# A change to a kernel

A Trainium2 kernel in raw Bass. Each change is traced through the code before it is run; then its result is given, and at the end why.

## The inputs

From the reference program:

~~~python
D_MODEL = 2048
BATCH = 1
SEQ = 256
DEPTH = 2
N_META = 16
GRID_W = 64
EPS = 1e-6
NA_HEADS = 8
NA_DIM = 128
NA_WIDTH = NA_HEADS * NA_DIM
WIN_H = 8
WIN_W = 16
NA_QB = 16
NA_KSPAN = NA_QB + WIN_W
ML_HEADS = 4
ML_QK = 128
ML_V = 256
ML_QK_WIDTH = ML_HEADS * ML_QK
ML_WIDTH = ML_HEADS * ML_V
ML_CHUNK = 64
MIX_WIDTH = NA_WIDTH + ML_WIDTH
EVEN_SIZES = (NA_WIDTH, NA_WIDTH, NA_WIDTH, ML_QK_WIDTH, ML_QK_WIDTH, ML_WIDTH, ML_WIDTH, 4 * ML_HEADS)
EVEN_IN = 3 * NA_WIDTH + 2 * ML_QK_WIDTH + 2 * ML_WIDTH + 4 * ML_HEADS
GLA_HEADS = 4
GLA_DK = 256
GLA_DV = 512
GLA_KW = GLA_HEADS * GLA_DK
GLA_VW = GLA_HEADS * GLA_DV
GLA_RANK = 16
GLA_TAU = 16.0
GLA_CHUNK = 64
ODD_SIZES = (GLA_KW, GLA_KW, GLA_VW, GLA_VW, GLA_RANK, GLA_RANK)
ODD_IN = 2 * GLA_KW + 2 * GLA_VW + 2 * GLA_RANK
D_FF = 5632
CONV_W = 3
N_EVEN = (DEPTH + 1) // 2
N_ODD = DEPTH // 2
kernel_name = 'hybrid_natten_mlstm_gla_encoder'
_drawn_inputs = setup_inputs
def setup_inputs(seed: int = 0) -> dict:
    key = jax.random.key(seed)
    ks = jax.random.split(key, 24)
    nrm = lambda kk, shape, scale: jax.random.normal(kk, shape, jnp.float32) * scale
    gain = lambda kk, shape: 1.0 + nrm(kk, shape, 0.02)
    f_bias = jnp.linspace(3.0, 6.0, ML_HEADS, dtype=jnp.float32)
    zeros_h = jnp.zeros((ML_HEADS,), jnp.float32)
    gate_offset = jnp.concatenate([zeros_h, f_bias, zeros_h, f_bias])
    return {
        'x': nrm(ks[0], (BATCH, SEQ, D_MODEL), 1.0),
        'meta_tokens': nrm(ks[1], (N_META, D_MODEL), 1.0),
        'norm_mix': gain(ks[2], (DEPTH, D_MODEL)),
        'norm_ffn': gain(ks[3], (DEPTH, D_MODEL)),
        'ab_w_in': nrm(ks[4], (N_EVEN, D_MODEL, EVEN_IN), D_MODEL ** -0.5),
        'ab_gate_bias': nrm(ks[5], (N_EVEN, 4 * ML_HEADS), 0.01) + gate_offset,
        'ab_q_gain': gain(ks[6], (N_EVEN, NA_DIM)),
        'ab_k_gain': gain(ks[7], (N_EVEN, NA_DIM)),
        'ab_rel_bias': nrm(ks[8], (N_EVEN, NA_HEADS, 2 * WIN_H - 1, 2 * WIN_W - 1), 0.02),
        'ab_ml_gain': gain(ks[9], (N_EVEN, ML_WIDTH)),
        'ab_w_out': nrm(ks[10], (N_EVEN, MIX_WIDTH, D_MODEL), MIX_WIDTH ** -0.5),
        'c_w_in': nrm(ks[11], (N_ODD, D_MODEL, ODD_IN), D_MODEL ** -0.5),
        'c_gate_up': nrm(ks[12], (N_ODD, 2, GLA_RANK, GLA_KW), GLA_RANK ** -0.5),
        'c_gate_bias': nrm(ks[13], (N_ODD, 2, GLA_KW), 0.1),
        'c_head_gain': gain(ks[14], (N_ODD, GLA_VW)),
        'c_w_out': nrm(ks[15], (N_ODD, GLA_VW, D_MODEL), GLA_VW ** -0.5),
        'ffn_w_up': nrm(ks[16], (DEPTH, D_MODEL, 2 * D_FF), D_MODEL ** -0.5),
        'ffn_conv_w': nrm(ks[17], (DEPTH, CONV_W, 2 * D_FF), CONV_W ** -0.5),
        'ffn_conv_b': nrm(ks[18], (DEPTH, 2 * D_FF), 0.01),
        'ffn_w_down': nrm(ks[19], (DEPTH, D_FF, D_MODEL), D_FF ** -0.5),
    }
def setup_inputs(seed=0):
    import zlib
    import numpy as np
    out = dict(_drawn_inputs(seed))
    spreads = {}
    factors = {'ab_q_gain': 8.0,
     'ab_k_gain': 8.0,
     'ab_rel_bias': 49.058,
     'ab_ml_gain': 5.2,
     'c_gate_bias': 2.868,
     'c_head_gain': 19.691,
     'ffn_conv_b': 5.145,
     'norm_ffn': 4.345}
    for name, (base, spread) in spreads.items():
        noise = np.random.default_rng([zlib.crc32(name.encode()), seed]).standard_normal(out[name].shape)
        drawn = base * np.exp(spread * noise) if base else spread * noise
        out[name] = __import__('jax').numpy.asarray(drawn.astype(out[name].dtype))
    for name, factor in factors.items():
        out[name] = (out[name] * factor).astype(out[name].dtype)
    return out
~~~

## The kernel

This version passes the check below. Parts that the changes do not touch are left out, as marked.

~~~python
import numpy as np
import concourse.bass as bass
from concourse import mybir
from contextlib import ExitStack
F32 = mybir.dt.float32
F32R = mybir.dt.float32r
BF16 = mybir.dt.bfloat16
U16 = mybir.dt.uint16
ALU = mybir.AluOpType
ACT = mybir.ActivationFunctionType
AX = mybir.AxisListType
P = 128
# ... lines 13 to 15 left out
T = SEQ + META
# ... lines 17 to 19 left out
GRID_W, WIN_W, WIN_H, ROWS = 64, 16, 8, SEQ // 64
NA_HEADS, ML_HEADS, GLA_HEADS = 8, 4, 4
NA_UNITS = 2 * NA_HEADS
NA_SCALE = 128 ** -0.5
ML_SCALE = 128 ** -0.5
GLA_SCALE = 256 ** -0.5
# ... lines 26 to 29 left out
RANK = 16
NEG = -1.0e30
AB_COLS, C_COLS = 48 * P, 48 * P
GATES, LRS = 16, 2 * RANK
V_MIX, V_FFN, V_ML, V_GLA, V_QG, V_KG, V_GB = 0, 32, 64, 72, 88, 89, 90
V_N = 106
# ... lines 36 to 40 left out
    def link(self, ins):
        ins.then_inc(self.sem, 1)
        self.n += 1
        self.eng.wait_ge(self.sem, self.off + self.n)
# ... lines 45 to 55 left out
def build(nc, x, meta_tokens, norm_mix, norm_ffn, ab_w_in, ab_gate_bias, ab_q_gain, ab_k_gain,
# ... lines 57 to 87 left out
    G = {g["name"]: g for g in gemms}
# ... lines 89 to 93 left out
    for g, before in zip(gemms[1:], gemms):
# ... lines 95 to 99 left out
    with ctx:
        place = {"at": 16512}
        def sb(name, shape, dt=F32, at=None):
            size = int(np.prod(shape[1:])) * (2 if dt in (BF16, U16) else 4)
            if at is None:
                at = place["at"]
                place["at"] = (at + size + 31) // 32 * 32
            assert at + size <= 229344, (name, at, size)
            return nc.alloc_sbuf_tensor_at(name, shape, dt, offset=at)
# ... lines 109 to 114 left out
        ident = sb("ident", [P, P])
        ones = sb("ones", [P, P])
        vec = sb("vec", [P, V_N])
# ... lines 118 to 120 left out
        tail = sb("tail", [P, T])
        gate_b = sb("gate_b", [GATES, 1])
        eps = sb("eps", [P, 3])
# ... lines 124 to 126 left out
        TB = T * 4
        GE = 48 * T + 3 * D
        proj_all = sb("proj_all", [P, GE + 8 * T], at=zone)
# ... lines 130 to 136 stand in the diff
        row_m = sb("row_m", [ML_HEADS, 2, T], at=M + 8 * TB)
        ml_x = sb("ml_x", [P, 2, T], at=M + 2 * TB)
        ml_p = sb("ml_p", [P, 2, T], at=M + 4 * TB)
# ... lines 140 to 142 left out
        tail_hi = sb("tail_hi", [P, KT, LRS], F32R, at=M + 5 * TB)
        tail_lo = sb("tail_lo", [P, KT, LRS], F32R, at=M + 5 * TB + KT * LRS * 4)
        e_sq = sb("e_sq", [P, 2, T], at=M)
# ... lines 146 to 152 stand in the diff
        q_rev = sb("q_rev", [P, NA_HEADS, 2 * P], at=zone + 24 * TB)
        sq2 = sb("sq2", [P, 2, 2, T], at=M + 2 * TB)
        rt2 = sb("rt2", [P, 2, T], at=M + 10 * TB)
# ... lines 156 to 158 left out
        bias = sb("bias", [P, 4, T], at=zone + 44 * TB)
# ... lines 160 to 182 left out
        ps = ctx.enter_context(nc.psum_tensor("ps", [P, 8, 512], F32))
        pm = [ps[:, 4 + b, :] for b in range(4)]
        names = {}
        def S(name):
            if name not in names:
                names[name] = ctx.enter_context(nc.semaphore(name))
            return names[name]
        landed = [S(f"weights_landed{j}") for j in range(4)]
        all_sems = """const_done gain_in param_in conv_in tail_in c_tail_in meta_in gup_in hi_done split_done used bank_free u_ready conv_mid gates_done
            silu_done mid_done mid_split act_chain dve_chain pool_chain xT_done h_dve h_act par_done par_evac
            sq_ready sq_added ss_ready rt_ready rs_ready x_hi act_ready n_ready tail_high tail_split tail_done tail_evac
            vt_done vt_copied qk_sq qk_ss qk_rt qk_ready rq_rt bias_ready
# ... lines 195 to 201 stand in the diff
            S(n)
        def bcast(ap, n, at=1):
# ... lines 204 to 263 left out
            return sum((len(v) if isinstance(v, tuple) else 1) for q, v in table.items() if q < t)
# ... lines 265 to 289 stand in the diff
        def cb(hd, d):
# ... lines 291 to 299 left out
        def _(sp):
            def fetch(g, i, s, wait=True):
# ... lines 302 to 313 left out
                dst = raw[:, s % 4, 0:kc * 256].rearrange("p (k c) -> p k c", k=kc)
# ... lines 315 to 334 left out
        def _(pool):
            chain = Chain(pool, S("pool_chain"))
            g_ = nc.gpsimd
# ... lines 338 to 342 left out
            g_.memset(v_tok[:, 0, 1024:2048], 0.0).then_inc(S("pads"), 1)
            chain.link(g_.memset(strip[:, :, :], 0.0))
            for d in range(2):
                sgn = 1 - 2 * d
# ... lines 347 to 352 stand in the diff
            pool.wait_ge(S("ml_cols"), 1)
            g_.memset(ml_ptm[:, :], 0.0).then_inc(S("pads"), 1)
            for hd in range(ML_HEADS):
                pool.wait_ge(S("po_sq"), hd + 1)
                g_.tensor_tensor(e_sq[:, 0, :], e_sq[:, 0, :], e_sq[:, 1, :], ALU.add).then_inc(S("po_sum"), 1)
            pool.wait_ge(S("ml_made"), 8)
            g_.memset(v_tok[:, 0, 0:1024], 0.0)
            g_.memset(pt_m[:, :, :], 0.0).then_inc(S("pads"), 1)
# ... lines 361 to 396 left out
                g_.tensor_tensor(a[:, 0, :], a[:, 0, :], a[:, 1, :], ALU.add).then_inc(S("po_sum"), 1)
        @block.scalar
        def _(act):
# ... lines 400 to 432 left out
            def evac(g, i, grp):
# ... lines 434 to 440 left out
                for m in range(2):
                    mt = i * 2 + (grp * FT + g["f0"] + m)
                    ins = A(acc[:, grp, m, o0:T], un[:, grp, m, o0:T], ACT.Identity,
                            bias=conv[:, g["layer"], 3, bass.ds(mt, 1)], scale=conv[:, g["layer"], 1, bass.ds(mt, 1)])
# ... lines 445 to 448 left out
            def gemm(g, first=None, beside=None, last_beside=None, late=LATE):
                def body(i, nxt, ni, side=None, late=None):
                    for s in range(8):
                        if side:
                            advance(side)
                        if s + 3 < 8:
                            if not (late and s < g.get("ahead", 0)):
                                hi(g, i, s + 3)
                        elif nxt:
                            hi(nxt, ni, s + 3 - 8)
                        if late:
                            if s in late:
                                evac(g, i, late[s])
                        elif s % g["gs"] == g["gs"] - 1:
                            evac(g, i, s // g["gs"])
                last, start = g["iters"] - 1, 0
                if first:
                    body(0, g, 1, first, late)
                    finish(first)
                    start = 1
                if beside:
                    for i in range(start, last):
                        body(i, g, i + 1, beside)
                else:
                    with act.Fori(start, last) as i:
                        body(i, g, i + 1)
                body(last, g["next"], 0, beside or last_beside)
            def norm_high(n, k):
                v0 = NORM_V[n]
                if n:
                    act.wait_ge(S("bank_free"), 2 + G[NORM_BEFORE[n]]["gr0"] + k // 2 + 1)
                A(act_hi[:, k, :, :], parted(h[:, k, :]), ACT.Copy, scale=vec[:, v0 + k:v0 + k + 1]).then_inc(S("x_hi"), 1)
            def square(q):
                A(sq[:, 4 * q:4 * q + 4, :], h[:, 4 * q:4 * q + 4, :], ACT.Square).then_inc(S("sq_ready"), 1)
            def norm_early(n):
                for k in range(0, NORM_EARLY[n], 2):
# ... lines 485 to 491 stand in the diff
            def norm(n):
                g = G[NORM_BEFORE[n]]
                act.wait_ge(S("used"), 8 * (g["it0"] + g["iters"]))
# ... lines 495 to 511 stand in the diff
                        act.wait_ge(S("tail_in"), 32)
# ... lines 513 to 519 stand in the diff
                    for j in range(2):
                        act.dma_start(gup[RANK * j:RANK * (j + 1), j, :], c_gate_up[0, j]).then_inc(S("gup_in"), 16)
                yield
                act.wait_ge(S("ss_ready"), n + 1)
                A(rstd[:, :], pm[0][:, 0:T], ACT.Sqrt, bias=eps[:, 0:1], scale=1.0 / D).then_inc(S("rt_ready"), 1)
                yield
                if n == 0:
                    yield
                    act.wait_ge(S("par_done"), 2)
                    flat = conv[:, :, :, :].rearrange("p a b c -> p (a b c)")
                    A(flat[:, 0:440], pm[2][:, 0:440], ACT.Copy)
                    A(flat[:, 440:704], pm[3][:, 0:264], ACT.Copy)
                    A(vec[:, V_FFN:V_N], pm[3][:, 264 + V_FFN:264 + V_N], ACT.Copy).then_inc(S("par_evac"), 1)
                    yield
# ... lines 534 to 540 stand in the diff
            def load_bias(n):
                hd, qt = n // 2, n % 2
                if n >= 4:
                    act.wait_ge(S("na_biased"), n - 3)
                for rr in range(2):
                    r = 2 * qt + 1 - rr
                    dst = bias[64 * rr:64 * rr + 64, n % 4, META:T].rearrange("p (r c) -> p r c", r=ROWS)
                    off = ab_rel_bias.offset + hd * 15 * 31 + (WIN_H - 1 - r) * 31 + (WIN_W - 1) - (GRID_W - 1)
                    act.dma_start(dst, bass.AP(ab_rel_bias.tensor, off, [[1, GRID_W], [31, ROWS], [1, GRID_W]])).then_inc(S(f"bias_in{n % 4}"), 16)
            def even():
                M_ = ML_HEADS
                for t in range(EVEN_TICKS):
                    for n, b in EVEN_VT.get(t - 1, ()):
# ... lines 554 to 569 stand in the diff
                          ACT.Copy).then_inc(S("ml_colc"), 1)
                    hd = at_tick(t, CB0 + 1, 1, M_)
                    if hd is not None:
# ... lines 573 to 575 left out
                        ins.then_inc(S("ml_cbk"), 1)
                    u = at_tick(t, MIX0 + 3, UNIT, 3 * M_)
                    if u is not None:
                        t0, tn = TILES[u % 3]
                        act.wait_ge(S("ml_ptdone"), u + 1)
# ... lines 581 to 590 stand in the diff
                        act.wait_ge(S("ml_stored"), hd + 1)
# ... lines 592 to 606 stand in the diff
                        act.wait_ge(S("ml_x_done"), u + 1)
                        A(ml_x[0:tn, :, :], ml_x[0:tn, :, :], ACT.Exp).then_inc(S("ml_w_done"), 1)
                    if t - 2 in QK_AT:
# ... lines 610 to 613 left out
                        A(rt2[:, k % 2, :], pm[2][:, 0:T], ACT.Sqrt, bias=eps[:, 0:1], scale=1.0 / P).then_inc(S("qk_rt"), 1)
                    if t in QK_AT:
                        k = QK_AT[t]
                        if k == 0:
                            act.wait_ge(S("ml_used"), 3 * M_)
                        if k >= 2:
                            act.wait_ge(S("qk_ss"), k - 1)
                        act.wait_ge(S("bank_free"), 2 + G["na_in"]["gr0"] + 4 + k // 2 + 1)
# ... lines 622 to 685 left out
            A(vec[:, 0:V_FFN], ps[:, 2, 0:V_FFN], ACT.Copy).then_inc(S("par_evac"), 1)
            act.wait_ge(S("par_evac"), 1)
            def first_high(p):
                act.wait_ge(S("xT_done"), 2 * p + 2)
                for k in (2 * p, 2 * p + 1):
                    A(act_hi[:, k, :, :], parted(ps[:, PAIR_BANK[p] + k % 2, 0:T]), ACT.Copy,
                      scale=vec[:, V_MIX + k:V_MIX + k + 1]).then_inc(S("x_hi"), 1)
            def first_weights(q):
                act.wait_ge(landed[q], 16)
                A(w_hi[:, q, :], raw[:, q, :], ACT.Copy).then_inc(S("hi_done"), 1)
            def fill_odd(p):
                act.wait_ge(S("act_ready"), 2 * p + 2)
                b = PAIR_BANK[p]
                A(h[:, 2 * p:2 * p + 2, :], ps[:, b:b + 2, 0:T], ACT.Copy).then_inc(S("h_act"), 1)
            first_weights(0)
            for p in range(KT // 2):
                first_high(p)
                if p in (1, 3, 5):
# ... lines 704 to 713 stand in the diff
            gemm(G["na_out"], last_beside=norm_early(1))
# ... lines 715 to 724 left out
            def decays():
                def decay_of(q):
                    act.wait_ge(S("gu_min"), q + 1)
                    b2 = bc[:, q % 2, 2 * (q // 2):2 * (q // 2) + 2, :]
                    A(b2, b2, ACT.Exp, scale=1.0 / GLA_TAU).then_inc(S("b_done"), 1)
# ... lines 730 to 748 left out
            def gla():
                act.wait_ge(S("bank_free"), 2 + G["v_in"]["gr0"])
                for t in range(GL_TICKS):
# ... lines 752 to 769 left out
                    if t - 1 in SUMMED:
                        hd = SUMMED[t - 1]
                        act.wait_ge(S("po_ss"), 4 + hd + 1)
                        A(bc[:, 0, 2 * hd, Q0:T], pm[2 + hd % 2][:, Q0:T], ACT.Sqrt, bias=eps[:, 1:2],
                          scale=1.0 / (512 * GLA_SCALE ** 2)).then_inc(S("po_rt"), 1)
# ... lines 775 to 819 left out
        def _(dve):
# ... lines 821 to 828 left out
            dve.sem_inc(S("bank_free"), 2)
# ... lines 830 to 845 left out
                    V.tensor_tensor(hh, banks, hh, ALU.add).then_inc(S("bank_free"), 1)
# ... lines 847 to 852 left out
                    V.tensor_tensor(ntmp[:, 2 * (gi % 2):2 * (gi % 2) + 2, :], banks, rs, ALU.mult).then_inc(S("bank_free"), 1)
# ... lines 854 to 856 left out
                    V.tensor_tensor(o, banks, rs, ALU.mult).then_inc(S("bank_free"), 1)
# ... lines 858 to 863 left out
                dve.sem_inc(S("bank_free"), 1)
# ... lines 865 to 895 left out
            def gemm(g, first=None, beside=None, last_beside=None, late=LATE):
                per = 7 if g["evac"] == "conv" else g["ng"] if g.get("wide") else 0
                def body(i, nxt, ni, side=None, late=None):
                    for s in range(8):
                        if side:
                            advance(side)
                        if s + 3 < 8:
                            if not (late and s < g.get("ahead", 0)):
                                lo(g, i, s + 3)
                        elif nxt:
                            lo(nxt, ni, s + 3 - 8)
                        if late:
                            if s in late:
                                evac(g, i, late[s])
                        elif s % g["gs"] == g["gs"] - 1:
                            evac(g, i, s // g["gs"])
                last, start = g["iters"] - 1, 0
                if first:
                    body(0, g, 1, first, late)
                    finish(first)
                    start = 1
                if beside:
                    for i in range(start, last):
                        body(i, g, i + 1, beside)
                else:
                    n0 = chain.n
                    with dve.Fori(start, last) as i:
                        chain.enter(i - start, per)
                        body(i, g, i + 1)
                    assert chain.n - n0 == per, (chain.n - n0, per)
                    chain.leave(last - start, per)
                body(last, g["next"], 0, beside or last_beside)
            def norm_low(n, k):
                v0, base = NORM_V[n], NORM_READY[n]
                dve.wait_ge(S("x_hi"), base + k + 1)
                V.scalar_tensor_tensor(act_lo[:, k, :, :], parted(h[:, k, :]), vec[:, v0 + k:v0 + k + 1], act_hi[:, k, :, :].bitcast(F32),
                                       ALU.mult, ALU.subtract).then_inc(S("act_ready"), 1)
            def norm_early(n):
                for k in range(0, NORM_EARLY[n], 2):
# ... lines 935 to 941 stand in the diff
                    yield
# ... lines 943 to 945 left out
            def sum_squares(n, q):
                added = S("sq_added")
                if q < 4:
                    dve.wait_ge(S("sq_ready"), 4 * n + q + 1)
                    V.tensor_tensor(sq[:, 0:4, :], sq[:, 0:4, :], sq[:, 4 * q:4 * q + 4, :], ALU.add).then_inc(added, 1)
                else:
                    w = 2 if q == 4 else 1
                    V.tensor_tensor(sq[:, 0:w, :], sq[:, 0:w, :], sq[:, w:2 * w, :], ALU.add).then_inc(added, 1)
                dve.wait_ge(added, 5 * n + q)
            def norm_side(n):
                soon = n in SOON
                for t in range(5 if soon else 6):
                    if 2 - soon <= t < 5 - 2 * soon:
                        sum_squares(n, t - 1 + 2 * soon)
# ... lines 960 to 966 stand in the diff
                                        ALU.subtract).then_inc(S("tail_split"), 1)
                    yield
                dve.wait_ge(S("rt_ready"), n + 1)
                V.reciprocal(rstd[:, :], rstd[:, :]).then_inc(S("rs_ready"), 1)
                dve.wait_ge(S("rs_ready"), n + 1)
                yield
                if n in (0, 2):
                    w = GATES if n == 0 else LRS
                    dve.wait_ge(S("tail_done"), n // 2 + 1)
                    ins = V.tensor_tensor(tail[0:w, :], pm[1][0:w, 0:T], rstd[0:w, :], ALU.mult)
                    if n == 0:
                        link(ins)
                        ins = V.tensor_scalar(tail[0:w, :], tail[0:w, :], gate_b[:, :], None, ALU.add)
                    ins.then_inc(S("tail_evac"), 1)
                    yield
            def turn(ap, d):
                return ap[:, d, ::-1] if d else ap[:, d, :]
# ... lines 984 to 1031 left out
            def soft_a(n):
# ... lines 1033 to 1036 left out
                V.scalar_tensor_tensor(na_s[:, n % 2, :], pm[n % 2][:, 0:T], col[:, 32 + n:33 + n], bias[:, n % 4, :],
                                       ALU.mult, ALU.add).then_inc(S("na_biased"), 1)
                dve.wait_ge(S("na_biased"), n + 1)
                V.tensor_reduce(col[:, n % 2:n % 2 + 1], na_s[:, n % 2, :], AX.X, ALU.max, negate=True).then_inc(S("na_max"), 1)
            def soft_b(n):
# ... lines 1042 to 1044 left out
                V.tensor_scalar(na_p[:, n % 2, :], na_p[:, n % 2, :], c, None, ALU.mult).then_inc(S("na_norm"), 1)
            def low(hd):
                dve.wait_ge(S("x_hi"), 24 + hd + 1)
                V.tensor_tensor(act_lo[:, 8 + hd, :, :], parted(ntmp[:, hd % 4, :]), act_hi[:, 8 + hd, :, :].bitcast(F32),
                                ALU.subtract).then_inc(S("act_ready"), 1)
# ... lines 1050 to 1065 stand in the diff
                        dve.wait_ge(S("ml_colc"), 1)
                        dve.wait_ge(S("mask_done"), 2)
                    u = at_tick(t, MIX0 + 1, UNIT, 3 * ML_HEADS)
                    if u is not None:
                        mix_p(u)
# ... lines 1071 to 1084 stand in the diff
                    if t - 3 in QK_AT:
                        normed_k(QK_AT[t - 3])
                    if t == RQ0 + 1:
# ... lines 1088 to 1095 left out
                    for k in Y_SPLIT.get(t, ()):
                        dve.wait_ge(S("x_hi"), KT + k + 1)
                        V.tensor_tensor(act_lo[:, k, :, :], parted(y_ml[:, k, :]), act_hi[:, k, :, :].bitcast(F32),
                                        ALU.subtract).then_inc(S("act_ready"), 1)
# ... lines 1100 to 1102 left out
            def decays():
                for q in range(8):
# ... lines 1105 to 1109 left out
                    V.scalar_tensor_tensor(b2, b2, 0.0, ge[:, :, :], ALU.min, ALU.subtract).then_inc(S("gu_min"), 1)
                    yield
            def gates_side():
                dve.wait_ge(S("act_ready"), NORM_READY[2] + KT)
                V.memset(proj[:, 0:8, 0:Q0], 0.0)
                V.memset(gup[:, :, :], 0.0).then_inc(S("gup_in"), 1)
# ... lines 1116 to 1122 stand in the diff
                    if i:
                        dve.wait_ge(S("gl_up"), steps.index((hd, i - 1)) + 1)
                    a = [bc[:, d, 2 * hd:2 * hd + 2, :] for d in range(2)]
                    lq, lk, rq, rk = left_of(hd, "q"), left_of(hd, "k"), right_of(hd, "q"), right_of(hd, "k")
                    if i == 0:
# ... lines 1128 to 1131 left out
                        V.tensor_tensor(lq, lq, a[1], ALU.mult).then_inc(S("gl_up"), 1)
# ... lines 1133 to 1194 left out
            def make(k):
# ... lines 1196 to 1202 left out
                V.tensor_tensor(o, o, proj[:, 32 + k, Q0:T], ALU.mult).then_inc(S("n_ready"), 1)
            def low_gla(k):
                dve.wait_ge(S("x_hi"), 64 + k + 1)
                V.tensor_tensor(act_lo[:, k, :, Q0 // 2:], parted(o_tile(k)[:, Q0:T]), act_hi[:, k, :, Q0 // 2:].bitcast(F32),
                                ALU.subtract).then_inc(S("act_ready"), 1)
            def first_low(p):
                for k in (2 * p, 2 * p + 1):
                    dve.wait_ge(S("x_hi"), k + 1)
                    V.scalar_tensor_tensor(act_lo[:, k, :, :], parted(ps[:, PAIR_BANK[p] + k % 2, 0:T]), vec[:, V_MIX + k:V_MIX + k + 1],
                                           act_hi[:, k, :, :].bitcast(F32), ALU.mult, ALU.subtract).then_inc(S("act_ready"), 1)
            lo(gemms[0], 0, 0)
            for p in range(KT // 2):
                first_low(p)
                if p in (1, 3, 5):
                    lo(gemms[0], 0, (p + 1) // 2)
# ... lines 1218 to 1226 stand in the diff
            gemm(G["na_out"], last_beside=norm_early(1))
# ... lines 1228 to 1250 left out
        def _(pe):
            mm = nc.tensor.matmul
# ... lines 1253 to 1322 left out
            def norm_side(n):
                for t in range(4 if n in SOON else 5):
                    yield
                if n == 0:
                    pe.wait_ge(S("h_dve"), 4)
                    pe.wait_ge(S("h_act"), 4)
                pe.wait_ge(S("sq_added"), 5 * n + 5)
                mm(pm[0][:, 0:T], ones[:, :], sq[:, 0, :], start=True, stop=True).then_inc(S("ss_ready"), 1)
                yield
                if n in (0, 2):
                    w = GATES if n == 0 else LRS
                    pe.wait_ge(S("tail_split"), n // 2 + 1)
                    for k in range(KT):
                        xh, xl = (x_[:, k, :, :].rearrange("p a b -> p b a") for x_ in (act_hi, act_lo))
                        mm(pm[1][0:w, 0:T], tail_hi[:, k, 0:w], xh, start=(k == 0), stop=False)
                        mm(pm[1][0:w, 0:T], tail_hi[:, k, 0:w], xl, start=False, stop=False)
                        ins = mm(pm[1][0:w, 0:T], tail_lo[:, k, 0:w], xh, start=False, stop=(k == KT - 1))
                    ins.then_inc(S("tail_done"), 1)
                    yield
                if n == 0:
                    pe.wait_ge(S("conv_in"), 16 * 8)
                    for j in range(8):
                        b = pm[2] if j < 5 else pm[3]
                        ins = tr(b[:, 88 * (j % 5):88 * (j % 5 + 1)], stage[0:88, j, :], ident[0:88, 0:88])
                    pe.wait_ge(S("param_in"), 16 * 6)
                    ins = tr(pm[3][:, 264:264 + V_N], stage[0:V_N, 8, :], ident[0:V_N, 0:V_N])
                    ins.then_inc(S("par_done"), 1)
                    yield
            def vt(n, src, b):
                tr(pm[b][0:META, 2 * P:3 * P], src[:, 0:META], ident[:, :])
                tr(pm[b][:, 0:P], src[:, META:META + P], ident[:, :])
                tr(pm[b][:, P:2 * P], src[:, META + P:T], ident[:, :]).then_inc(S("vt_done"), 1)
            def weigh(o, v0, ptt, ptm):
                mm(o, v_tok[:, 0, v0:v0 + P], ptm, start=True, stop=False)
                mm(o, v_tok[:, 1, v0:v0 + P], ptt[:, 0, :], start=False, stop=False)
                return mm(o, v_tok[:, 2, v0:v0 + P], ptt[:, 1, :], start=False, stop=True)
            def even():
                gr = G["na_in"]["gr0"]
                for t in range(EVEN_TICKS):
# ... lines 1362 to 1370 stand in the diff
                            for d in range(2):
                                for q, row in enumerate((row_m, row_f)):
# ... lines 1373 to 1376 left out
                    if hd is not None:
                        if hd == 0:
                            pe.wait_ge(S("sel_done"), 1)
                            pe.wait_ge(S("ml_c"), 1)
                            pe.wait_ge(S("ml_colc"), 1)
                        else:
                            pe.wait_ge(S("ml_cbk"), hd)
                        for d in range(2):
                            ins = mm(pm[d][:, 0:T], selrow[:, hd, :], row_c[:, d, :], start=True, stop=True)
                        ins.then_inc(S("ml_cb"), 1)
                    u = at_tick(t, MIX0, UNIT, 3 * ML_HEADS)
# ... lines 1388 to 1400 stand in the diff
                        else:
                            pe.wait_ge(S("po_rt"), hd)
                        for e in range(2):
                            ins = weigh(pm[e][:, 0:T], 1024 + hd * 256 + e * P, ml_ptt, ml_ptm[:, :])
                        ins.then_inc(S("ml_pv"), 1)
                    u = at_tick(t, MIX0 + 2, UNIT, 3 * ML_HEADS)
                    if u is not None:
                        tn = TILES[u % 3][1]
                        pe.wait_ge(S("ml_pn"), u + 1)
                        if u >= 1:
                            pe.wait_ge(S("ml_ptcopied"), u)
                        b = pm[3]
# ... lines 1413 to 1419 stand in the diff
                    if t - 1 in QK_AT:
                        k = QK_AT[t - 1]
# ... lines 1422 to 1424 left out
                        else:
                            pe.wait_ge(S("ml_ptcopied"), 3 * ML_HEADS)
                        mm(pm[2][:, 0:T], ones[:, :], sq2[:, k % 2, 1, :], start=True, stop=True)
                        for tt, (t0, tn) in enumerate(TILES):
                            x_ = sq2[:, k % 2, 0, t0:t0 + tn]
                            c = k if tt == 0 else 8 + 2 * k + tt - 1
                            ins = mm(pm[3][0:tn, c:c + 1], x_, ones[:, 0:1], start=True, stop=True)
# ... lines 1432 to 1448 stand in the diff
                        pe.wait_ge(S("rq_rt"), 1)
                        for hd in range(NA_HEADS):
                            ins = mm(pm[3][0:META, META * hd:META * (hd + 1)], proj[:, hd, 0:META], proj[:, 8 + hd, 0:META], start=True, stop=True)
# ... lines 1452 to 1457 left out
                    if t in NA_AT:
# ... lines 1459 to 1461 left out
                        if n < 2:
                            pe.wait_ge(S("vt_copied"), 10)
# ... lines 1464 to 1562 left out
            tr(ps[:, 2, 0:V_FFN], stage[0:V_FFN, 8, :], ident[0:V_FFN, 0:V_FFN]).then_inc(S("par_done"), 1)
# ... lines 1564 to 1570 stand in the diff
            gemm(G["na_out"])
# ... lines 1572 to 1624 left out
~~~

## The check

Each version is built for the chip and then run in the instruction-level simulator with its race detector on. The run must end, and the outputs must be finite and agree with the reference within bounds. A version can fail by a data race, a semaphore race, a deadlock, NaN or inf, wrong values, a read of memory that it has not written, or a refusal by the build. The simulator fills memory that was never written with NaN and refuses most reads of bytes that still belong to an earlier tile.

## Change 1, to the kernel above

~~~diff
--- before.py
+++ after.py
@@ -130,7 +130,7 @@
         proj = proj_all[:, 0:48 * T].rearrange("p (k t) -> p k t", t=T)
         v_tok = sb("v_tok", [P, 3, D], at=zone + 48 * TB)
         M = zone + 48 * TB + 3 * D * 4
-        row_c = sb("row_c", [ML_HEADS, 2, T], at=M)
+        row_c = sb("row_c", [P, 2, T], at=M)
         row_f = sb("row_f", [ML_HEADS, 2, T], at=M + 2 * TB)
         row_l = sb("row_l", [ML_HEADS, 2, T], at=M + 4 * TB)
         row_b = sb("row_b", [ML_HEADS, 2, T], at=M + 6 * TB)
@@ -146,7 +146,7 @@
         e_rr = sb("e_rr", [P, T], at=M + 16 * TB)
         SW = META + 2 * P + P + META
         strip = sb("strip", [P, 2, SW], at=M + 10 * TB)
-        selrow = sb("selrow", [ML_HEADS, ML_HEADS, P], at=M + 10 * TB + 2 * SW * 4)
+        selrow = sb("selrow", [P, ML_HEADS, P], at=M + 10 * TB + 2 * SW * 4)
         cols = sb("cols", [P, 3, 2, 2, ML_HEADS], at=M + 10 * TB + 2 * SW * 4 + 2048)
         den = sb("den", [P, 8], at=M + 10 * TB + 2 * SW * 4 + 2048 + 192)
         y_ml = sb("y_ml", [P, 8, T], at=zone + 32 * TB)
@@ -195,7 +195,7 @@
             na_scores na_biased na_max na_exp na_norm na_ptdone na_ptcopied na_pv na_stored mask_done
             nm_scores nm_max nm_exp nm_norm nm_ptdone nm_ptcopied
             pads ml_sel ml_c ml_cbk ml_ln ml_nm ml_en ml_cols ml_colc ml_cb ml_scores ml_x_done ml_w_done ml_pn ml_used
-            ml_ptdone ml_ptcopied ml_pv ml_stored ml_made po_sq po_sum po_ss po_rt po_gate
+            ml_ptdone ml_ptcopied ml_pv ml_stored ml_normed ml_made po_sq po_sum po_ss po_rt po_gate
             gu_mm gu_x gu_ln gu_min b_done gl_kc gl_km gl_up gl_g gl_cp gl_pv gl_stored
             lmask_done out_done out_evac out_sent sel_done""".split()
         for n in all_sems:
@@ -265,25 +265,28 @@
         NORM_V = [V_MIX, V_FFN, V_MIX + KT, V_FFN + KT]
         NORM_READY = [0, 32, 48, 80]
         NORM_EARLY = [0, 8, 12, 8]
-        SOON = (1, 3)
+        SOON = (0, 1, 3)
         LATE, SOON_LATE = {6: 0, 7: 1}, {5: 0, 7: 1}
         PAIR_BANK = [4 if p % 3 == 0 else 6 if p % 3 == 1 else 2 for p in range(KT // 2)]
         FETCH_AFTER = {0: 0, 2: 1, 4: 2, 6: 3}
         NORM_BEFORE = [None, "na_out", "down02", "gl_out1"]
         VT_COL = [1024 + P * n for n in range(8)] + [P * n for n in range(8)] + [P * n for n in range(16)]
-        EVEN_TICKS = 72
-        EVEN_VT = {2: ((0, 2), (1, 3)), 3: ((2, 2), (3, 3)), 4: ((4, 2),), 5: ((5, 3),), 6: ((6, 2),), 7: ((7, 3),),
-                   46: ((8, 0), (9, 1)), 53: ((10, 3),), 55: ((11, 3),), 58: ((12, 3),), 60: ((13, 3),), 63: ((14, 3),), 65: ((15, 3),)}
-        CB0 = 5
-        MIX0, UNIT, PER_HEAD = 9, 2, 6
-        QK_AT = {t: k for k, t in enumerate((33, 34, 36, 37, 39, 40, 42, 43))}
-        BIAS0 = 41
-        QK_FIRST = 33
-        RQ0, META0 = 45, 47
-        NA_AT = {48 + 5 * n // 4: n for n in range(NA_UNITS)}
+        EVEN_TICKS = 104
+        EVEN_VT = {17: ((0, 0), (1, 1)), 18: ((2, 0), (3, 1)), 27: ((4, 1),), 28: ((5, 1),), 29: ((6, 1),), 30: ((7, 1),),
+                   78: ((8, 0), (9, 1)), 87: ((10, 3),), 88: ((11, 3),), 89: ((12, 3),), 94: ((13, 3),), 98: ((14, 3),), 99: ((15, 3),)}
+        CB0 = 10
+        MIX0, UNIT, PER_HEAD = 15, 3, 9
+        WEIGH0 = MIX0 + 10
+        SIGMOID = {42: 0, 43: 1, 44: 2, 45: 3}
+        GATED = {46: 0, 48: 1, 50: 2, 58: 3}
+        QK_AT = {t: k for k, t in enumerate((61, 62, 65, 66, 69, 70, 73, 74))}
+        BIAS0 = 70
+        QK_FIRST = 61
+        RQ0, META0 = 76, 78
+        NA_AT = {t: n for n, t in enumerate((79, 80, 81, 82, 83, 87, 88, 89, 90, 92, 93, 94, 95, 97, 98, 99))}
         WEIGH_AT = {t + 3: n // 2 for t, n in NA_AT.items() if n % 2}
-        NA_HIGH = {56: 0, 57: 1, 58: 2, 60: 3, 63: 4, 65: 5, 68: 6, 70: 7}
-        Y_SPLIT = {53: range(0, 4), 54: range(4, 8)}
+        NA_HIGH = {88: 0, 89: 1, 91: 2, 93: 3, 96: 4, 98: 5, 101: 6, 103: 7}
+        Y_SPLIT = {85: range(0, 4), 86: range(4, 8)}
         def at_tick(t, start, every, count):
             n = (t - start) // every
             return n if (t - start) % every == 0 and 0 <= n < count else None
@@ -347,6 +350,8 @@
                 g_.affine_select(out=strip[:, d, :], in_=strip[:, d, :], compare_op=ALU.is_ge, fill=NEG,
                                  base=sgn * (META + P), pattern=[[-sgn, SW]],
                                  channel_multiplier=sgn).then_inc(S("mask_done"), 1)
+            pool.wait_ge(S("par_evac"), 2)
+            g_.memset(row_c[:, :, :], 0.0).then_inc(S("pads"), 1)
             chain.link(g_.memset(selrow[:, :, :], 0.0))
             g_.affine_select(out=selrow[:, :, :], in_=selrow[:, :, :], compare_op=ALU.not_equal, fill=1.0, base=0,
                              pattern=[[-1, ML_HEADS], [0, P]], channel_multiplier=1).then_inc(S("sel_done"), 1)
@@ -485,7 +490,7 @@
                     norm_high(n, k)
                     norm_high(n, k + 1)
                     yield
-                if n in SOON:
+                if n in SOON[1:]:
                     for q in range(2):
                         square(q)
                         yield
@@ -495,17 +500,16 @@
                 for k in range(NORM_EARLY[n], KT):
                     norm_high(n, k)
             def norm_side(n):
-                for q in range(2 if n in SOON else 0, 4):
-                    if n == 0:
-                        act.wait_ge(S("h_dve"), q + 1)
-                        act.wait_ge(S("h_act"), q + 1)
-                    square(q)
+                for q in range(2 if n in SOON[1:] else 0, 4):
                     if n == 0:
                         load_more(q)
+                    if n or q == 0:
+                        square(q if n else 3)
                     yield
                 if n == 0:
                     load_more(4)
-                yield
+                else:
+                    yield
                 if n in (0, 2):
                     o, w = (0, GATES) if n == 0 else (GATES, LRS)
                     if n == 0:
@@ -513,7 +517,7 @@
                     else:
                         act.wait_ge(S("c_tail_in"), 16)
                     A(tail_hi[:, :, 0:w], tail_w[:, :, o:o + w], ACT.Copy).then_inc(S("tail_high"), 1)
-                if n in SOON:
+                if n in SOON[1:]:
                     yield
                 if n == 2:
                     act.wait_ge(S("gup_in"), 1)
@@ -534,7 +538,7 @@
             def vt_copy(n, b):
                 act.wait_ge(S("vt_done"), n + 1)
                 if n in (0, 8, 16):
-                    act.wait_ge(S("pads"), {0: 1, 8: 3, 16: 4}[n])
+                    act.wait_ge(S("pads"), {0: 1, 8: 4, 16: 5}[n])
                 c = VT_COL[n]
                 A(v_tok[0:META, 0, c:c + P], pm[b][0:META, 2 * P:3 * P], ACT.Copy)
                 A(v_tok[:, 1:3, c:c + P], strided(pm[b], [[P, 2], [1, P]]), ACT.Copy).then_inc(S("vt_copied"), 1)
@@ -554,16 +558,20 @@
                         vt_copy(n, b)
                     if t == 1:
                         act.wait_ge(S("ml_sel"), 1)
+                        act.wait_ge(S("pads"), 2)
                         for j in range(4):
-                            ins = A((row_f if j % 2 else row_c)[:, j // 2, :], pm[j][0:M_, 0:T], ACT.Copy)
+                            dst = row_f[:, j // 2, :] if j % 2 else row_c[0:M_, j // 2, :]
+                            ins = A(dst, pm[j][0:M_, 0:T], ACT.Copy)
                         chain.link(ins)
+                    if t == 2:
                         chain.link(A(row_l[:, :, :], row_f[:, :, :], ACT.Abs))
                         chain.link(A(row_l[:, :, :], row_l[:, :, :], ACT.Exp, scale=-1.0))
+                    if t == 3:
                         A(row_l[:, :, :], row_l[:, :, :], ACT.Ln, bias=1.0).then_inc(S("ml_ln"), 1)
-                    if t == 3:
+                    if t == 7:
                         act.wait_ge(S("ml_nm"), 1)
                         A(row_f[:, :, :], row_l[:, :, :], ACT.Exp).then_inc(S("ml_en"), 1)
-                    if t == 5:
+                    if t == 9:
                         act.wait_ge(S("ml_cols"), 1)
                         A(cols[:, 1:3, :, :, :].rearrange("p a b c d -> p (a b c d)"), pm[0][:, 16:48], ACT.Copy)
                         A(cols[0:META, 0, :, :, :].rearrange("p b c d -> p (b c d)"), pm[0][0:META, 0:16],
@@ -581,10 +589,10 @@
                         if u % 3 == 0 and u:
                             act.wait_ge(S("ml_pv"), u // 3)
                         if u == 0:
-                            act.wait_ge(S("pads"), 2)
+                            act.wait_ge(S("pads"), 3)
                         A(ml_ptm[0:META, t0:t0 + tn], pm[3][0:META, 2 * P:2 * P + tn], ACT.Copy)
                         A(ml_ptt[:, :, t0:t0 + tn], strided(pm[3], [[P, 2], [1, tn]]), ACT.Copy).then_inc(S("ml_ptcopied"), 1)
-                    hd = at_tick(t, MIX0 + 9, PER_HEAD, M_)
+                    hd = at_tick(t, WEIGH0 + 1, PER_HEAD, M_)
                     if hd is not None:
                         act.wait_ge(S("ml_pv"), hd + 1)
                         A(y_ml[:, 2 * hd:2 * hd + 2, :], ps[:, 4:6, 0:T], ACT.Copy).then_inc(S("ml_stored"), 1)
@@ -592,15 +600,17 @@
                         if hd:
                             act.wait_ge(S("po_ss"), hd)
                         A(e_sq[:, :, :], y_ml[:, 2 * hd:2 * hd + 2, :], ACT.Square).then_inc(S("po_sq"), 1)
+                    hd = at_tick(t, WEIGH0 + 3, PER_HEAD, M_)
+                    if hd is not None:
+                        act.wait_ge(S("po_ss"), hd + 1)
+                        if hd:
+                            act.wait_ge(S("ml_normed"), hd)
+                        A(e_rr[:, :], pm[0][:, 0:T], ACT.Sqrt, bias=eps[:, 0:1], scale=1.0 / 256).then_inc(S("po_rt"), 1)
+                    if t in SIGMOID:
+                        hd = SIGMOID[t]
                         act.wait_ge(S("bank_free"), 2 + G["na_in"]["gr0"])
                         o_ = proj[:, 40 + 2 * hd:42 + 2 * hd, :]
                         A(o_, o_, ACT.Sigmoid).then_inc(S("po_gate"), 1)
-                    hd = at_tick(t, MIX0 + 11, PER_HEAD, M_)
-                    if hd is not None:
-                        act.wait_ge(S("po_ss"), hd + 1)
-                        if hd:
-                            act.wait_ge(S("ml_made"), 2 * hd)
-                        A(e_rr[:, :], pm[0][:, 0:T], ACT.Sqrt, bias=eps[:, 0:1], scale=1.0 / 256).then_inc(S("po_rt"), 1)
                     u = at_tick(t, MIX0, UNIT, 3 * M_)
                     if u is not None:
                         tn = TILES[u % 3][1]
@@ -704,10 +714,16 @@
                     first_weights((p + 1) // 2)
                 if p % 2 == 0 and p:
                     fill_odd(p - 1)
+                if p in (3, 5, 7):
+                    act.wait_ge(S("h_dve"), (p - 1) // 2)
+                    act.wait_ge(S("h_act"), (p - 1) // 2)
+                    square((p - 3) // 2)
             hi(gemms[0], 0, 4)
             fill_odd(7)
+            act.wait_ge(S("h_dve"), 4)
+            act.wait_ge(S("h_act"), 4)
             mixers = even()
-            gemm(G["ml_in"], first=norm_side(0), last_beside=mixers)
+            gemm(G["ml_in"], first=norm_side(0), beside=mixers, late=SOON_LATE)
             gemm(G["na_in"], beside=mixers)
             gemm(G["ml_out"], beside=mixers)
             finish(mixers)
@@ -935,7 +951,7 @@
                     norm_low(n, k)
                     norm_low(n, k + 1)
                     yield
-                if n in SOON:
+                if n in SOON[1:]:
                     yield
                     yield
                     sum_squares(n, 1)
@@ -960,7 +976,7 @@
                     if t == 4 - soon:
                         sum_squares(n, 4)
                         sum_squares(n, 5)
-                    if t == 5 and n in (0, 2):
+                    if t == (5 if n else 4) and n in (0, 2):
                         o, w = (0, GATES) if n == 0 else (GATES, LRS)
                         dve.wait_ge(S("tail_high"), n // 2 + 1)
                         V.tensor_tensor(tail_lo[:, :, 0:w], tail_w[:, :, o:o + w], tail_hi[:, :, 0:w].bitcast(F32),
@@ -1050,16 +1066,16 @@
             def even():
                 one = bass.AP(ones, 0, [[P, ML_HEADS], [0, T]])
                 for t in range(EVEN_TICKS):
-                    if t == 2:
+                    if t == 4:
                         dve.wait_ge(S("ml_ln"), 1)
                         link(V.scalar_tensor_tensor(row_l[:, :, :], row_f[:, :, :], 0.0, row_l[:, :, :], ALU.min, ALU.subtract))
                         V.tensor_tensor_scan(turn(row_b, 0), one, turn(row_l, 0), 0.0, ALU.mult, ALU.add)
                         link(V.tensor_tensor_scan(turn(row_b, 1), one, turn(row_l, 1), 0.0, ALU.mult, ALU.add))
-                        V.tensor_tensor(row_c[:, :, :], row_c[:, :, :], row_b[:, :, :], ALU.subtract).then_inc(S("ml_c"), 1)
+                        V.tensor_tensor(row_c[0:ML_HEADS, :, :], row_c[0:ML_HEADS, :, :], row_b[:, :, :], ALU.subtract).then_inc(S("ml_c"), 1)
                         dve.wait_ge(S("ml_c"), 1)
-                    if t == 3:
-                        V.tensor_tensor_scan(turn(row_m, 0), one, turn(row_c, 0), 0.0, ALU.mult, ALU.max)
-                        link(V.tensor_tensor_scan(turn(row_m, 1), one, turn(row_c, 1), 0.0, ALU.mult, ALU.max))
+                    if t == 5:
+                        V.tensor_tensor_scan(turn(row_m, 0), one, turn(row_c[0:ML_HEADS, :, :], 0), 0.0, ALU.mult, ALU.max)
+                        link(V.tensor_tensor_scan(turn(row_m, 1), one, turn(row_c[0:ML_HEADS, :, :], 1), 0.0, ALU.mult, ALU.max))
                         link(V.scalar_tensor_tensor(row_l[:, :, :], row_b[:, :, :], -1.0, row_m[:, :, :], ALU.mult, ALU.subtract))
                         V.tensor_scalar(row_m[:, :, :], row_m[:, :, :], -1.0, None, ALU.mult).then_inc(S("ml_nm"), 1)
                     if t == MIX0:
@@ -1071,14 +1087,19 @@
                     u = at_tick(t, MIX0, UNIT, 3 * ML_HEADS)
                     if u is not None:
                         mix_x(u)
-                    hd = at_tick(t, MIX0 + 12, PER_HEAD, ML_HEADS)
+                    hd = at_tick(t, WEIGH0 + 4, PER_HEAD, ML_HEADS)
                     if hd is not None:
                         dve.wait_ge(S("po_rt"), hd + 1)
                         link(V.reciprocal(e_rr[:, :], e_rr[:, :]))
                         for k in (2 * hd, 2 * hd + 1):
-                            link(V.scalar_tensor_tensor(y_ml[:, k, :], y_ml[:, k, :], vec[:, V_ML + k:V_ML + k + 1], e_rr[:, :],
-                                                        ALU.mult, ALU.mult))
-                            dve.wait_ge(S("po_gate"), hd + 1)
+                            ins = V.scalar_tensor_tensor(y_ml[:, k, :], y_ml[:, k, :], vec[:, V_ML + k:V_ML + k + 1], e_rr[:, :],
+                                                         ALU.mult, ALU.mult)
+                        ins.then_inc(S("ml_normed"), 1)
+                    if t in GATED:
+                        hd = GATED[t]
+                        dve.wait_ge(S("ml_normed"), hd + 1)
+                        dve.wait_ge(S("po_gate"), hd + 1)
+                        for k in (2 * hd, 2 * hd + 1):
                             V.tensor_tensor(y_ml[:, k, :], y_ml[:, k, :], proj[:, 40 + k, :], ALU.mult).then_inc(S("ml_made"), 1)
                     if t == QK_FIRST:
                         link(V.tensor_tensor(vec[:, V_KG:V_KG + 1], vec[:, V_KG:V_KG + 1], vec[:, V_QG:V_QG + 1], ALU.mult))
@@ -1116,7 +1137,7 @@
                 yield from norm_side(2)
             def gla():
                 dve.wait_ge(S("lmask_done"), 14)
-                dve.wait_ge(S("pads"), 4)
+                dve.wait_ge(S("pads"), 5)
                 def step(n):
                     hd, i = steps[n]
                     dve.wait_ge(S("gl_g"), units.index((hd, i)) + 1)
@@ -1218,9 +1239,11 @@
                 if p % 2 == 0:
                     b = PAIR_BANK[p]
                     V.tensor_copy(h[:, 2 * p:2 * p + 2, :], ps[:, b:b + 2, 0:T]).then_inc(S("h_dve"), 1)
+                if p == 6:
+                    sum_squares(0, 1)
             lo(gemms[0], 0, 4)
             mixers = even()
-            gemm(G["ml_in"], first=norm_side(0), last_beside=mixers)
+            gemm(G["ml_in"], first=norm_side(0), beside=mixers, late=SOON_LATE)
             gemm(G["na_in"], beside=mixers)
             gemm(G["ml_out"], beside=mixers)
             finish(mixers)
@@ -1362,9 +1385,9 @@
                     if t == 0:
                         pe.wait_ge(S("tail_evac"), 1)
                         for j in range(4):
-                            ins = mm(pm[j][0:ML_HEADS, 0:T], ident[0:GATES, 4 * j:4 * j + 4], tail[0:GATES, :], start=True, stop=True)
+                            ins = mm(pm[j][0:ML_HEADS, 0:T], ident[:, 4 * j:4 * j + 4], tail[:, :], start=True, stop=True)
                         ins.then_inc(S("ml_sel"), 1)
-                    if t == 4:
+                    if t == 8:
                         pe.wait_ge(S("ml_nm"), 1)
                         pe.wait_ge(S("ml_en"), 1)
                         for tt, (t0, tn) in enumerate(TILES):
@@ -1388,13 +1411,14 @@
                     if u is not None:
                         hd, (t0, tn) = u // 3, TILES[u % 3]
                         if u == 0:
-                            pe.wait_ge(S("bank_free"), 2 + gr)
-                            pe.wait_ge(S("vt_copied"), 8)
+                            pe.wait_ge(S("bank_free"), 2 + 4)
+                            pe.wait_ge(S("ml_ln"), 1)
                         else:
                             pe.wait_ge(S("ml_used"), u)
                         mm(pm[2][0:tn, 0:T], proj[:, 24 + hd, t0:t0 + tn], proj[:, 28 + hd, :], start=True, stop=True).then_inc(S("ml_scores"), 1)
-                    hd = at_tick(t, MIX0 + 8, PER_HEAD, ML_HEADS)
+                    hd = at_tick(t, WEIGH0, PER_HEAD, ML_HEADS)
                     if hd is not None:
+                        pe.wait_ge(S("vt_copied"), 8 if hd else 4)
                         pe.wait_ge(S("ml_ptcopied"), 3 * hd + 3)
                         if hd == 0:
                             pe.wait_ge(S("ml_cbk"), ML_HEADS)
@@ -1413,7 +1437,7 @@
                         tr(b[0:META, 2 * P:2 * P + tn], ml_sum[0:tn, 0:META], ident[0:tn, 0:tn])
                         tr(b[:, 0:tn], ml_sum[0:tn, META:META + P], ident[0:tn, 0:tn])
                         tr(b[:, P:P + tn], ml_sum[0:tn, META + P:T], ident[0:tn, 0:tn]).then_inc(S("ml_ptdone"), 1)
-                    hd = at_tick(t, MIX0 + 10, PER_HEAD, ML_HEADS)
+                    hd = at_tick(t, WEIGH0 + 2, PER_HEAD, ML_HEADS)
                     if hd is not None:
                         pe.wait_ge(S("po_sum"), hd + 1)
                         mm(pm[0][:, 0:T], ones[:, :], e_sq[:, 0, :], start=True, stop=True).then_inc(S("po_ss"), 1)
@@ -1432,17 +1456,21 @@
                         ins.then_inc(S("qk_ss"), 1)
                     for n, b in EVEN_VT.get(t, ()):
                         if n < 8:
-                            pe.wait_ge(S("bank_free"), 2 + 8)
+                            pe.wait_ge(S("bank_free"), 2 + 4 + n // 2 + 1)
                         else:
                             pe.wait_ge(S("bank_free"), 2 + gr + 8 + (n - 8) // 2 + 1)
                         if n < 2:
-                            pe.wait_ge(S("ml_ln"), 1)
+                            pe.wait_ge(S("ml_cbk"), ML_HEADS)
+                        elif n < 4:
+                            pe.wait_ge(S("vt_copied"), n - 1)
                         elif n < 8:
-                            pe.wait_ge(S("vt_copied"), n - 1)
+                            pe.wait_ge(S("ml_stored"), 1)
+                            pe.wait_ge(S("vt_copied"), n)
                         elif n < 10:
                             pe.wait_ge(S("po_rt"), ML_HEADS)
                         else:
                             pe.wait_ge(S("na_stored"), sum(1 for q in WEIGH_AT if q < t))
+                            pe.wait_ge(S("vt_copied"), n)
                         vt(n, proj[:, E_ML[n] if n < 8 else E_NA[n - 8], :], b)
                     if t == META0:
                         pe.wait_ge(S("qk_ready"), NA_HEADS)
@@ -1564,7 +1592,7 @@
             for p in range(3):
                 turn_in(p)
             mixers = even()
-            gemm(G["ml_in"], first=norm_side(0), last_beside=mixers)
+            gemm(G["ml_in"], first=norm_side(0), beside=mixers)
             gemm(G["na_in"], beside=mixers)
             gemm(G["ml_out"], beside=mixers)
             finish(mixers)
~~~

### Trace

1. The hunks, in order.
 - `row_c` and `selrow` grow from 4 to 128 partitions, same offsets.
 - New semaphore `ml_normed`.
 - `SOON` gains 0; the even tick tables are redrawn (104 ticks, UNIT 3, PER_HEAD 9, WEIGH0 25).
 - Pool: waits `par_evac` >= 2, memsets `row_c`, increments `pads`; later `pads` waits move up by one.
 - Act: squares of norm 0 move into the first loop; `even` ticks are spread; Sigmoid and Sqrt are reordered.
 - Vector: `sum_squares(0, 1)` at p == 6; tail split at t == 4; multiply split from gating.
 - PE: selection matmul over 128 partitions of `ident` and `tail`; V transposes and weighing are moved.
 - All three: `gemm(G["ml_in"], first=norm_side(0), beside=mixers)`, with `late=SOON_LATE` on act and vector.

2. Operand `tail[:, :]` is now read on 128 partitions, while `tail_evac` covers `tail[0:w, :]`, w = 16. Who writes partitions 16..127 of `tail`? The printed lines write only `tail[0:w, :]`. Lines such as 338 to 342 of the pool, which sit before the memsets of `v_tok` and `strip`, are left out, and `tail` is allocated as `[P, T]` already in the passing version, although it needs 32 rows at most. The allocation implies a full-height use, perhaps `gup` matmuls with padded operands; `gup` is memset in full by `V.memset(gup[:, :, :], 0.0)`, and its gates read `tail` as the other operand, so a zeroed `tail` would be needed there too. The deciding memset is unprinted.

3. `row_c` as `[P, 2, T]` at M: per-partition bytes M to M + 2*TB, with TB = 272*4 = 1088, so 2176 bytes. Other tiles there include `e_sq` at M, `[P, 2, T]`; `tail_hi` at M + 5*TB is clear of it. `stage`, `sq` and `tail_w` are in omitted lines. The new wait is `par_evac` >= 2, after `par_done` 2, so all parameter transposes from `stage` have been read by then. The sequence on act is `par_evac` 1 before the first loop, 2 in norm_side(0). If `sq` were over M, `ss_ready` precedes `rt_ready` on act, and the `par_evac` 2 copy follows act's wait on `ss_ready`, so square reads are over. The `tail_w` read by act for norm 0 precedes it as well. The vector's `tail_lo` read of `tail_w` for norm 0 is before `tail_split`; PE waits `tail_split` before its tail matmuls, which come before `par_done` 2 in PE order. Closed for all those readers.

4. Does Pool reach the memset without a cycle? Pool needs `par_evac` 2, produced in norm_side(0). `selrow` and `sel_done` now come later; PE waits `sel_done` at t = 10. Act's t == 1 waits `pads` >= 2: the v_tok memset gives 1, row_c gives 2. The next, `ml_ptm`, waits `ml_cols` >= 1 and gives 3; `v_tok` and `pt_m` at `ml_made` 8 give 4; vt_copy(8) waits 4 and 16 waits 5. First-count `pads` 1 for n = 0 holds. All increments are on Pool. Pool cores run apart, but the earlier memset's increment is counted per instruction and completes on all cores, and row_c's waits 2 on the count. Closed.

5. `selrow` and `row_c` now meet in `mm(pm[d][:, 0:T], selrow[:, hd, :], row_c[:, d, :])` over K = 128. `selrow` is affine_select over 128 partitions: the fill lands where partition == hd, others 0. Rows 4..127 of `row_c` are 0. Product is finite. Is `selrow` free of older data at M + 10*TB + 2*SW*4? SW = 16+256+128+16 = 416, so M + 10880 + 3328 = M + 14208, length 2048, ending M + 16256; `cols` begins there. Same bytes, more partitions. `strip` above was already 128 partitions at M + 10880 and written by Pool earlier, without the new wait, so the neighbourhood is free by then; `selrow` is now even later. The reader `row_c` at `hd` == 0 waits `ml_c`, `ml_colc`, `sel_done`; `ml_c` follows act's copies, which follow `pads` 2. PE observes that transitively.

6. `e_sq` at M overwrites `row_c` at WEIGH0 + 1 = 26. `ml_cbk` = 4 is waited by PE at weigh of head 0 before `ml_pv`; act waits `ml_pv`. Closed.

7. Norm 0 square order. Act: p=3 square(0) after `h_dve` >= 1, `h_act` >= 1; p=5 square(1) at 2; p=7 square(2) at 3; square(3) in norm_side after 4. Act's `fill_odd(p-1)` at p = 2, 4, 6 gives `h_act` 1, 2, 3. At p = 3: 1 available. p = 5: 2. p = 7: 3. Vector copies at p = 0, 2, 4, 6 give `h_dve` 1..4. No cycle. square(q) reads h[4q:4q+4]: pairs 2q, 2q+1, matching copy p = 2q and fill of 2q+1. `sq_ready` counts 1..4.

8. Vector sums at n = 0: soon gives `for t in range(5)`, `2 - 1 <= t < 3` so t = 1, 2 call sum_squares(0, t+1) = 2, 3. With sum 1 at p == 6 total is sums 1, 2, 3, then t = 3 gives 4, 5. `sq_added` = 5. At p == 6 `sq_ready` >= 2 needs square(1) at act's p = 5, which needs `h_dve` 2 (vector p = 2). Act at p=5 needs first_high(5), transposes by PE. Vector at p == 6 has finished first_low(6), which needed act's `x_hi` for pair 6, after p = 5. Fine. Does the `sq` region overlap something alive, such as `stage`? For norm 0 `sq` earlier was written in norm_side(0), while `stage` is read by PE in the last norm_side(0) step, so `sq` does not share with it. `load_more(0)` runs before square(3), the other `load_more` calls after it; `stage` is unshared for the same cause.

9. Banks in this early stage: squares read `h`, not PSUM. `pm[0]` = bank 4 is written by `ss_ready` matmul after `sq_added` 5. PE waits `h_dve` 4 and `h_act` 4, so banks 4..7 fill reads ended. But first_low of pair 7 (PAIR_BANK[7] = 6) reads banks 6, 7, and pair 6 reads bank 4; `act_ready` 14 is waited by act's `fill_odd(7)` at 16. Closed through `h_act` 4.

10. Tick alignment of norm_side(0). PE: 4 yields, then ss (yield), tail (yield), params (yield): 7 ticks plus the final resume, then exhausted; `finish(first)` drains. Act: q=0..3 yields, no extra yield, tail_high, no yield for `SOON[1:]`, yield, rt, yield, yield, par_evac. Vector: t = 0..4 yields, tail split at t = 4 before its yield. PE's tail matmul at tick 5 needs `tail_split` from vector tick 4 and `tail_high` from act tick 4. PE tick 4 needs `sq_added` 5 from vector tick 3. Vector's t=2 needs `sq_ready` 4 from act tick 0. Good; act tick 5 waits `ss_ready` (PE 4). Vector tick 5 waits `rt_ready` (act 5), vector tick 6 `tail_done`.

11. The late evacuation: `SOON_LATE` {5: 0, 7: 1} on iteration 0. `if late: ... lo/hi` skip depends on `g.get("ahead", 0)`. This path is used for other norms already. `ml_in` with ahead defined (hi called to slot 4 beforehand) skips s < ahead. PE's first-iteration group ordering is in omitted lines; it received no `late`. For group 0, act/vector must evacuate at s=5 after PE computed it. The weight splits for s + 3 at s = 5 are skipped to `elif nxt`, which calls slots of the next iteration. No cycle appears printed.

12. `ml_in` now runs mixers from iteration 1, all iterations. V columns: `n < 8` waits `bank_free` 2 + 4 + n//2 + 1; scores wait 2 + 4 for q, k. `proj[:, 24..31]` are q,k: eight tiles, four groups of two; V eight tiles, four groups. This matches if `ml_in` goes q, k, V first, and the older `2 + 8` for all V confirms eight groups. Act reaches `vt_copy` at t 18; the order of iteration against ticks is per s: iteration 1 ticks 0..7, 2 8..15. Scores at t=15 need 3 iterations' groups at most: 4 groups = iterations 0, 1. V n=0 at t 17 needs group 5 (iteration 2). n=2 at 18 needs group 6, evacuated in iteration 2 at s=7 (tick 15). n = 4 at 27: groups 7, 8 iteration 3 (ticks 16..23). Good. Sigmoid at t=42: `bank_free` 2 + gr0 of na_in; `ml_in` total: o-gate 8 tiles also, 12 groups, iterations 4,5 until tick 39. Good.

13. PSUM `pm` sharing: V at 17 uses pm[0]/pm[1] after `ml_cbk` 4; CB at 10..13, pool of evacuation at 11..14. n=2,3 at 18 wait `vt_copied` n-1. n=4.. at 27 use pm[1]; weigh at 25 waits `vt_copied` 4, `ml_stored` 1 at act 26; `vt_copied` n. Head 1 weigh at 34 waits 8. Pm[1] at 27..30 against `po_ss` pm[0] at 27: separate banks. V at 78 waits `po_rt` 4: reached at t=55. n=10 pm[3] at 87 with `vt_copied` 10; NA uses of pm[3] at unprinted lines; the `NA_AT` ticks 79 and 80 (n<2) wait `vt_copied` 10. Transposes of na P into pm[3] at t+2 perhaps; vt at 87 waits `bank_free`, `na_stored` and `vt_copied`. sum(q < 87) over WEIGH_AT: n odd t = 80, 82 → weigh 83, 85, giving 2. n=4 (t=83) P transposes near tick 85..86, whose copy may not be covered by `na_stored` 2 when their bank is pm[3].

14. Is that real? The old table put vt at 53 with NA at 48,49,50,51,53: `WEIGH_AT` 52, 54 → count 1 before 53; n = 2 transposed about tick 52..53. That spacing also ran past a stored head, so the unprinted P transposes either wait or lie elsewhere. Undecided by printed lines.

15. Gating: `y_ml` multiply at WEIGH0 + 4 = 29, 38, 47, 56; GATED 46, 48, 50, 58, each after its norm. `ml_normed` is one increment after two independent writes; in-order completion covers the first. `e_rr` rewrite waits `ml_normed` hd. `ml_made` total 8. Sigmoid 45 precedes GATED 58. `po_sq`, `po_sum` order is unchanged.

16. Weighing order: the riskiest access is `tail[:, :]`, whose rows 16..127 rest on an unprinted initial write, backed by its full height and no hunk shrinking it. The rest closes on waits; forecast is a pass with moderate confidence.

Verdict before the run: it passes the check (chance of passing: 66 in 100).

### Result

The version failed with a data race.

~~~text
PsumBankConflict: PSUM bank conflict (core 0): PE WRITE(ps) and the earlier Activation READ(ps) both use PSUM bank 6, partitions 0-31, and nothing orders them: the earlier instruction is Activation instruction #58 and engine PE is only synchronized with Activation instructions through #56.
Prior Instruction I-2077 : ACT Activation wait:S[par_done]>=2 out=[dt.float32@conv_58_set:[[704, 128], [1, 440]]] in=[dt.float32@ps_set+3072:[[4096, 128], [1, 440]], 0, 1, 0] func=ActivationFunctionType.Copy 
Current Instruction I-9843 :  PE Matmult out=[dt.float32@ps_set+3072:[[4096, 4], [1, 272]]] in=[dt.float32@tail_61_set:[[272, 128], [1, 272]], dt.float32@ident_55_set+8:[[128, 128], [1, 4]]] start_tensor_calc=True stop_tensor_calc=True tile_size=(128, 32) tile_position=(0, 0) 
  Fil
~~~

## Trying a fix

Both accesses start at `ps_set+3072`; with 512 elements a bank this is bank 6, `pm[2]`. The earlier one is act's copy of 440 columns of `pm[2]` into `conv` after `par_done` 2. The later one reads `ident` at offset 8, so it is the j = 2 selection matmul of PE's tick 0. PE is synchronized with Activation through #56, the copy is #58. Tick 0 waits only for `tail_evac`, a vector increment which says nothing of act's parameter copies. `beside=mixers` in `gemm(G["ml_in"], ...)` set this off: tick 0 now runs in iteration 1, soon after `norm_side(0)`, instead of in the last iteration; the waits of the iterations between likely covered the copies. The j = 3 matmul has the same gap on `pm[3]`. `par_evac` 2, on the last copy, covers both banks. The message is cut at its end.

~~~diff
--- before.py
+++ after.py
@@ -1385,4 +1385,5 @@
                     if t == 0:
                         pe.wait_ge(S("tail_evac"), 1)
+                        pe.wait_ge(S("par_evac"), 2)
                         for j in range(4):
                             ins = mm(pm[j][0:ML_HEADS, 0:T], ident[:, 4 * j:4 * j + 4], tail[:, :], start=True, stop=True)
~~~

The second `par_evac` increment follows all copies out of `pm[2]` and `pm[3]` in act's order, so all four selection matmuls start after those reads. No cycle arises: act reaches it in `norm_side(0)`, needing only `par_done` 2, which PE has already issued. No count or space changes. The remaining risk is a fault hidden so far, chiefly the unprinted initial write of `tail` above row 15 and the unprinted NA bank waits under the redrawn ticks. Chance of passing: 77 in 100.

The patched version passed the check.

The run confirms that the added wait orders the pair, and the check found no fault behind it; it was not run on a chip. The patch cures the fault and keeps the change. It gives up PE's freedom to start tick 0 while the parameter copies run. "needing only `par_done` 2" is false: in `norm_side(0)` ScalarE also waits for `tail_in` and `ss_ready` first. What protected the earlier version remains a guess at left-out lines, PE's `gemm` among them.

## Why change 1 failed

By the Trainium skill's PSUM page, a TensorE write and a ScalarE read in one bank and quadrant at once raise `PSUM_COLLISION`, so on a chip the run can end with an error status and the copy can take wrong data (not run); an early write also replaces parameters not yet copied. ScalarE is strict FIFO, so one count on the last copy covers the earlier ones.

The trace in hindsight. Step 9 is true in what it states but incomplete. It examined early bank reuse but stopped at the `pm[0]` sum and the `h` copies, never asking who last read `pm[1]` to `pm[3]` before the t == 0 matmuls. Step 2 quoted that instruction's operand and treated only the rows of `tail`, not the outputs. Step 10 had the facts in its tick counts, and step 12 noted that the mixers run from iteration 1. Step 3 even used `par_evac` 2 for Pool, but asked nothing of PE.

Step 16's "The rest closes on waits" is false: no printed wait on PE covered ScalarE's parameter copies, and the passing forecast rested on it. Step 14 left its `pm[3]` suspicion open; the patched version has the same lines and the check reported no fault there. The same holds for step 2's unprinted `tail` rows.

To carry over. When a side stream is moved to start earlier beside a matmul loop, list the last access by another engine to every PSUM bank that its first instructions write, and check that the waits still in front of them, direct or through another engine, cover those accesses without the iterations that used to lie between.
